# A change to a kernel

A Trainium2 kernel in raw Bass. Each change is traced through the code before it is run; then its result is given, and at the end why.

## The inputs

From the reference program:

~~~python
D_MODEL = 1024
BATCH = 1
SEQ = 256
DEPTH = 2
GRID_W = 64
CTX_LEN = 256
EPS = 1e-6
ROPE_BASE = 10000.0
QBLK = 128
HEAD_DIM = 64
SWA_HEADS = 4
SWA_KV_HEADS = 2
WINDOW = 128
DIFF_HEADS = 4
DIFF_QK_DIM = 32
DIFF_V_DIM = 64
MLA_HEADS = 4
MLA_Q_RANK = 192
MLA_KV_RANK = 128
MLA_NOPE = 64
MLA_ROPE = 32
MLA_V = 64
GDN_HEADS = 4
GDN_DK = 64
GDN_DV = 64
GDN_CONV = 5
GDN_CHUNK = 64
GDN_QKV = 2 * GDN_HEADS * GDN_DK + GDN_HEADS * GDN_DV
N_EXPERTS = 64
N_GROUPS = 8
TOPK_GROUPS = 4
TOP_K = 6
EXPERT_FF = 256
SHARED_FF = 256
ROUTED_SCALE = 2.5
MOE_BLOCK = 128
IN_SPLITS = (
    SWA_HEADS * HEAD_DIM,
    SWA_KV_HEADS * HEAD_DIM,
    SWA_KV_HEADS * HEAD_DIM,
    DIFF_HEADS * 2 * DIFF_QK_DIM,
    DIFF_HEADS * 2 * DIFF_QK_DIM,
    DIFF_HEADS * DIFF_V_DIM,
    MLA_Q_RANK,
    MLA_KV_RANK,
    MLA_ROPE,
    GDN_QKV,
    GDN_HEADS * GDN_DV,
    GDN_HEADS,
    GDN_HEADS,
    GDN_HEADS,
    GDN_HEADS,
)
IN_WIDTH = sum(IN_SPLITS)
~~~

The reference program's inputs, by name, type and shape:

~~~text
x: float32 [1, 256, 1024]
c: float32 [1, 1024]
ctx: float32 [1, 256, 1024]
c_ctx: float32 [1024]
w_ada: float32 [2, 1024, 6144]
b_ada: float32 [2, 6144]
norm1_g: float32 [2, 1024]
norm2_g: float32 [2, 1024]
w_in: float32 [2, 1024, 2672]
w_out: float32 [2, 1024, 1024]
swa_sinks: float32 [2, 4]
diff_lq1: float32 [2, 32]
diff_lk1: float32 [2, 32]
diff_lq2: float32 [2, 32]
diff_lk2: float32 [2, 32]
diff_norm_g: float32 [2, 64]
mla_q_norm_g: float32 [2, 192]
mla_kv_norm_g: float32 [2, 128]
mla_w_uq: float32 [2, 192, 384]
mla_w_ukv: float32 [2, 128, 512]
gdn_conv_w: float32 [2, 5, 768]
gdn_a_log_f: float32 [2, 4]
gdn_a_log_b: float32 [2, 4]
gdn_dt_bias_f: float32 [2, 4]
gdn_dt_bias_b: float32 [2, 4]
gdn_norm_g: float32 [2, 64]
moe_w_router: float32 [2, 1024, 64]
moe_bias: float32 [2, 64]
moe_w_gate: float32 [2, 64, 1024, 256]
moe_w_up: float32 [2, 64, 1024, 256]
moe_w_down: float32 [2, 64, 256, 1024]
shared_w_gate: float32 [2, 1024, 256]
shared_w_up: float32 [2, 1024, 256]
shared_w_down: float32 [2, 256, 1024]
final_norm_g: float32 [1024]
~~~

## The kernel

This version passes the check below. Parts that the changes do not touch are left out, as marked.

~~~python
from contextlib import ExitStack
import math
import numpy as np
import concourse.bass as bass
from concourse import mybir
from concourse.alu_op_type import AluOpType as ALU
ACT = mybir.ActivationFunctionType
AX = mybir.AxisListType
F32 = mybir.dt.float32
I32 = mybir.dt.int32
P = 128
D, KD = 1024, 1024 // P
SEQ = 256
T, NT, NLAT = 512, 4, 2
DEPTH = 2
# ... lines 16 to 20 left out
SLOT = KD * 768
# ... lines 22 to 102 left out
class Steps:
# ... lines 104 to 113 left out
    def done(self, engine, step, layer, *at, by=1):
        name = self.name(engine, step, layer)
        self.count[name] = self.count.get(name, 0) + by
        key = (engine, step, layer, *at)
        assert key not in self.seen, key
        self.seen[key] = self.count[name]
        return self.sem(name), by
    def after(self, engine, step, layer, *at):
        name = self.name(engine, step, layer)
        value = self.known[(engine, step, layer, *at)] if self.known else 1
        return self.sem(name), value
LATE = [(0, j, h) for j in range(3, 8) for h in range(2)] + [(1, j, h) for j in range(8) for h in range(2)]
def ring_chunks():
    late = [(l, 'half', 2 * j + h, 4 + k % 2) for k, (l, j, h) in enumerate(LATE)]
    first = ([(0, 'ada', j, j) for j in range(3)] + [(0, 'in', 3, 0), (0, 'in', 0, 1)] + late[:8] + [(0, 'in', 1, 0)]
             + late[8:16] + [(0, 'in', 2, 1)] + late[16:24] + [(0, 'mla', 0, 0)] + late[24:]
             + [(0, 'out', 0, 1), (0, 'out', 1, 0), (0, 'router', 0, 2), (0, 'shared', 0, 1)])
    second = [(1, 'in', 3, 0), (1, 'in', 0, 1), (1, 'in', 1, 2), (1, 'in', 2, 0), (1, 'mla', 0, 1), (1, 'out', 0, 0), (1, 'out', 1, 1),
              (1, 'router', 0, 2), (1, 'shared', 0, 0)]
# ... lines 133 to 141 left out
def build(nc, io, out, known):
    with ExitStack() as ctx:
        st = Steps(nc, ctx, known)
        done, after = st.done, st.after
        def sb(name, n, parts=P, dt=F32):
# ... lines 147 to 152 stand in the diff
        h_t = sb('h_t', KD * T)
        rows = [sb(f'rows{l}', P) for l in range(DEPTH)]
        cols = [sb(f'cols{l}', 118) for l in range(DEPTH)]
        BCW = 192 + 128 + 64 + 64 + 4 + 64 + 128 + 16
        bc = [sb(f'bc{l}', BCW) for l in range(DEPTH)]
        mod = [sb(f'mod{l}', 96) for l in range(DEPTH)]
        amp = [sb(f'amp{l}', 32) for l in range(DEPTH)]
        small = sb('small', 128)
        cond = sb('cond', KD * 32)
        flags = sb('flags', DEPTH, dt=I32)
        ARENA = 21296
        arena = sb('arena', ARENA)
        bank = [ctx.enter_context(nc.psum_tensor(f'bank{b}', [P, 512], F32)) for b in range(8)]
        def C(name):
            return cst[:, CO[name][0]:CO[name][1]]
        def area(at, *dims, parts=P, dt=None):
            n = int(np.prod(dims))
            assert at + n <= ARENA, (at, n)
            v = arena[0:parts, at:at + n]
            if dt is not None:
                v = v.bitcast(dt)
            if len(dims) == 2:
                v = v.rearrange("p (a b) -> p a b", b=dims[1])
            if len(dims) == 3:
                v = v.rearrange("p (a b c) -> p a b c", b=dims[1], c=dims[2])
            return v, at + n
        ident, ones = C('ident'), C('ones')
        xT = x_t[:].rearrange("p (c t) -> p c t", t=T)
        hT = h_t[:].rearrange("p (c t) -> p c t", t=T)
        Y = h_t[:].rearrange("p (i n) -> p i n", n=D)
# ... lines 183 to 187 left out
        DZ, at = area(0, NT, 272)
        GP, at_gdn = area(at, 6, 520)
        x_rows, _ = area(at_gdn, NT, D)
        AV, at = area(at_gdn, NT, 128)
        BV, at = area(at, NT, 256)
        QMT, at_pa = area(at, 4, T, parts=96)
        CC, _ = area(at, NT, 352)
        rstd_s, n_at = area(at, T)
        rstd_t, n_at = area(n_at, T)
        PA, at_pb = area(at_pa, NT, 384)
        QM, _ = area(at_pa, NT, 384)
        PX3, _ = area(at_pa, 3, 512)
        PB, at_qa = area(at_pb, NT, 512)
        KMT, _ = area(at_pb, 4, T, parts=96)
        DD, _ = area(at_pb, NT, 8, 64)
# ... lines 203 to 209 stand in the diff
        DSQ = ring[:, KD * 512:KD * 512 + NT * 4 * 64].rearrange("p (i n) -> p i n", n=64)
        DKT, at = area(at, 2, T)
        CV, _ = area(at, 6, T)
        PX = [PX3[:, q] for q in range(3)] + [area(at + 512, 512)[0]] + [ring[:, 2 * SLOT + 2048 + 512 * q:2 * SLOT + 2560 + 512 * q] for q in range(4)]
        CQT, at = area(at, 2, T, parts=96)
        CKT, at = area(at, T)
        KV, at = area(at, NT, 512)
# ... lines 217 to 222 stand in the diff
        RINV, at = area(at, NT, 16)
        ESINK, at = area(at, NT, 4)
        SST, at = area(at, NT, 4)
        GT, _ = area(NT * 272, NT, 768)
        at = at_gdn + 6 * T
        GQ, at = area(at, NT, 512, parts=64)
        GK, at = area(at, NT, 512, parts=64)
        at_w = at + 8 * NT * 8
        GA, at = area(ARENA - 256, NT, 8)
        GG, at = area(at, NT, 8)
        GB, at = area(at, NT, 8)
        GC, at = area(at, NT, 8)
        GN, at = area(at, NT, 8)
        GW, _ = area(at, NT * 8)
        GD, at = area(at, NT, 8)
        EG, at = area(at, NT, 8)
        EKD, at = area(at, NT, 8)
        BEG = GA
        QSQ = ring[:, 2 * SLOT:2 * SLOT + NT * 8 * 64].rearrange("p (i n) -> p i n", n=64)
        GSQ, _ = area(at_w, NT * 4, 64)
        blocks = [arena[:, q:q + 512] for q in list(range(at_gdn, at_gdn + 3072 - 511, 512)) + list(range(at_w, ARENA - 256 - 511, 512))]
        blocks += [ring[:, q:q + 512] for q in range(2 * SLOT, 3 * SLOT, 512)]
# ... lines 245 to 253 left out
        YT, _ = area(at_gdn, KD, T)
        WK, at = area(0, NT, 6)
        WS, at = area(at, NT)
        VT, at = (arena[0:NE, at:at + T], at + T)
        LST, at = (arena[0:NE, at:at + T], at + T)
        LEFT, at = area(at, 1)
        COLS = NE * (T // CAP + 1)
        KEYS, at = area(at, NE, parts=NE)
        PERM, at = area(at, NE, parts=NE)
        RANKC, at = area(at, 8, parts=NE)
        MASK, at = area(at, NT, NE)
        EID, at = area(at, NE, parts=1, dt=I32)
        CODI, at = (arena[:, at:at + COLS].bitcast(I32), at + COLS)
        TOKI, at = (arena[:, at:at + COLS].bitcast(I32), at + COLS)
        cix, at = (arena[:, at:at + 3].bitcast(I32), at + 3)
        tix, at = (arena[:, at:at + 3].bitcast(I32), at + 3)
        at_sh = at
        HR, _ = area(at_sh, NT, D)
        xg, at = area(at, 3, D)
        SH1, _ = area(at + 2 * T, 2, T)
        SH2, _ = area(at + 4 * T, 2, T)
        xgT, at = area(at, 2, D)
        sg, at = area(at, 2, FF)
        hh, at = area(at, 2, FF)
        hhT, at = area(at, 2, FF)
        extra_at, fifth_at = ARENA - SLOT, ARENA - 2 * SLOT
        assert at <= fifth_at, (at, fifth_at)
        rstd2_s, at = area(fifth_at, T)
        rstd2_t, at = area(at, T)
        LG, at = area(at, NT, 64)
        CH, at = area(at, NT, 64)
        TOP8, at = area(at, NT * 8, 8)
        GSC, at = area(at, NT, 8)
        GT8, at = area(at, NT, 8)
        GIX, at = area(at, NT, 8, dt=I32)
        GIF, at = area(at, NT, 8)
        GMK, at = area(at, NT, 8)
        OHG, at = area(at, NT * 4, 8)
        E8, at = area(at, NT, 8)
        EIX, at = area(at, NT, 8, dt=I32)
        EIF, at = area(at, NT, 8)
        OH, at = area(at, NT * 6, 64)
        OH2, at = area(at, NT * 6, 64)
        VC, at = area(at, NT, 64)
        SCORES, at = area(at, T)
        SHIFT, at = area(at, 2)
# ... lines 300 to 303 left out
        rows_at, at = area(at_sh, 12, D)
# ... lines 305 to 311 left out
        def chunk(l, kind, j=0):
            return slot(SLOT_OF[l, kind, j])
        def loaded(l, kind, j=0):
            return st.sem(f'slot{SLOT_OF[l, kind, j]}_loaded'), 48 * (TURN_OF[l, kind, j] + 1)
# ... lines 316 to 341 left out
        PIECES = [(0, 0, 384, [(PA, 0, 0, 256), (PA, 256, 256, 128)]),
# ... lines 343 to 366 left out
        def m_sem(l, name):
            return st.sem(f'{name}_{l}')
# ... lines 369 to 378 left out
        def load_rows(queue, l):
            def row(dst, n, src):
                queue.dma_start(rows[l][dst:dst + n, :], src).then_inc(*done('DMA', 'rows.all', l, dst, by=16))
# ... lines 382 to 391 left out
        def _(sp):
            def load_chunk(l, kind, j):
                before = BEFORE[l, kind, j]
                if kind == 'router':
                    sp.wait_ge(*after('DVE', 'gdn.end', l))
                elif before:
                    sp.wait_ge(*freed(*before))
                elif l > 0 and (kind, j) != ('in', 3):
                    sp.wait_ge(*after('PE', 'comb.turn', l - 1, SLOT_OF[l, kind, j] + 1))
                elif l > 0:
                    sp.wait_ge(*after('DMA', f'comb{NT - 1}.rows', 0, l - 1))
                    sp.wait_ge(m_sem(l - 1, 'down_done'), len(moe_units(l - 1)))
                v, s = chunk(l, kind, j), st.sem(f'slot{SLOT_OF[l, kind, j]}_loaded')
                def put(dst, src):
                    sp.dma_start(dst, src).then_inc(s, 16)
# ... lines 407 to 413 left out
                if kind == 'in':
                    src = io['w_in'][l].rearrange("(k p) n -> p k n", p=P)
# ... lines 416 to 439 left out
                                     'router': ('rt.logits', l, tiles(l) - 1), 'shared': ('sh.down', l, 7)}[kind])
            def load_expert(l, e, n, gu_sem, dn_sem):
# ... lines 442 to 444 left out
                sp.dma_start(gu[:, 0], w[0].rearrange("(p k) n -> p k n", k=KD)).then_inc(gu_sem, 16)
                sp.dma_start(gu[:, 1], w[1].rearrange("(p k) n -> p k n", k=KD)).then_inc(gu_sem, 16)
                sp.dma_start(dn, w[2].rearrange("(p k) n -> p k n", k=2)).then_inc(dn_sem, 16)
            def load_unit(l, u):
                unit, n0 = moe_units(l)[u], loads_of(l)[u]
                rows = [io[k][l] for k in ('moe_w_gate', 'moe_w_up', 'moe_w_down')]
                at_e = []
                for m, r in enumerate(unit):
                    n = n0 + m
                    if r < FIXED:
                        at_e.append([w[r] for w in rows])
                    else:
                        e = sp.value_load(EID[0:1, r:r + 1], min_val=0, max_val=NE - 1)
                        at_e.append([w[bass.ds(e, 1)].rearrange("o a b -> (o a) b") for w in rows])
                    gu, _ = expert_views(expert_slot(l, n))
                    if n >= SLOTS:
                        sp.wait_ge(m_sem(l, 'up_done'), unit_of(l, n - SLOTS) + 1)
                    elif n == 4:
                        sp.wait_ge(*after('DVE', 'rt.wts', l))
                    elif n > 0:
                        sp.wait_ge(*freed(l, *EXPERT_AFTER[n]))
                    else:
                        sp.wait_ge(*after('DVE', 'gdn.end', l))
                    for g in range(2):
                        sp.dma_start(gu[:, g], at_e[m][g].rearrange("(p k) n -> p k n", k=KD)).then_inc(st.sem(f'gu{n % SLOTS}_loaded'), 16)
                for m, r in enumerate(unit):
                    n = n0 + m
                    _, dn = expert_views(expert_slot(l, n))
# ... lines 473 to 478 stand in the diff
                             ).then_inc(*done('DMA', 'x.rows', 0, s, by=16))
            load_rows(sp, 0)
            for j in range(3):
# ... lines 482 to 487 stand in the diff
                    load_unit(l, u)
                n_units, rounds = len(moe_units(l)), len(more_starts(l))
                sp.wait_ge(*after('DVE', 'rt.flag', l))
                with sp.If(sp.value_load(flags[0:1, l:l + 1], min_val=0, max_val=NE * CODES) > 0):
                    with sp.Fori(0, NE) as e:
                        sp.wait_ge(m_sem(l, 'down_done'), rounds * e + n_units)
                        load_expert(l, e, 0, m_sem(l, 'more_loaded'), m_sem(l, 'more_loaded'))
                    sp.wait_ge(m_sem(l, 'down_done'), NE * rounds + n_units)
# ... lines 496 to 540 left out
        def scan_bank(l, s, d, name):
            return 4 * d + scan_order(l, d).index((s, name)) % 4
# ... lines 543 to 577 left out
        TR = ([(lambda i, h=h: PA[:, i, P * h:P * h + P], QAT[:, h], P, 64 ** -0.5)
# ... lines 579 to 584 left out
        TM = ([(lambda i, h=h: QM[:, i, 96 * h:96 * h + 96], QMT[:, h], 96, 96 ** -0.5) for h in range(4)]
# ... lines 586 to 622 left out
        def _(pe):
            def mm(o, a, b, first=True, last=True):
                return pe.matmul(o, a, b, start=first, stop=last)
            def tr(o, a):
                return pe.transpose(o, a, ident[0:a.shape[0], 0:a.shape[0]])
            def wait(*step):
                pe.wait_ge(*after(*step))
            def stay_busy(b, n):
                for _ in range(n):
                    mm(bank[b][:], ident, cst[:, 0:512])
# ... lines 633 to 637 left out
            def modulate(j, b):
# ... lines 639 to 644 left out
                last.then_inc(*done('PE', 'mod.chunk', 0, j))
            def turn_modulation(j):
                wait('DVE', 'mod.rows', 0, j)
                for m in range(6):
                    q = 2 * (6 * j + m)
                    last = mm(bank[7][:, q:q + 2], RW[:, j % 2, P * m:P * m + P], C('fold'))
                last.then_inc(*done('PE', 'mod.turn', 0, j))
            def modulate_half(k):
                lw, j, h = LATE[k]
                pe.wait_ge(*loaded(lw, 'half', 2 * j + h))
                if k >= 1:
                    wait('ACT', 'mod.rows', *LATE[k - 1])
                w = kview(chunk(lw, 'half', 2 * j + h), 384)
                for q in range(KD):
# ... lines 659 to 671 stand in the diff
            wait('DMA', 'x.rows', 0, 1)
            for c in range(KD):
                if c == 7:
                    wait('DVE', 'start.cols', 0, 0)
# ... lines 676 to 678 left out
            for l in range(DEPTH):
# ... lines 680 to 684 left out
                if l == 0:
                    for j in range(3):
                        if j >= 2:
                            wait('DVE', 'mod.rows', 0, j - 2)
                        modulate(j, 2 + 2 * (j % 2))
                        if j == 1:
                            squares_sum(0, 'norm1', T, hT)
# ... lines 692 to 704 left out
                for u in range(UNITS):
                    if u >= 4:
                        wait(evac_engine(u), 'proj.out', l, u - 4)
                    if u < 6:
# ... lines 709 to 712 left out
                        for k in range(KD):
                            if u == 0:
                                wait('ACT', 'norm1.bias', l, k)
                            last = mm(bank[u % 4][:, 0:n], w[:, k, P * u:P * u + P], hT[:, k, 0:n], k == 0, k == KD - 1)
                        last.then_inc(*done('PE', 'proj.dqkv', l, u))
                    else:
                        pi, i = divmod(u - 6, NT)
                        j, a, _, _ = PIECES[pi]
# ... lines 721 to 724 left out
                        for x, y in piece_spans(l, pi, i):
                            for k in range(KD):
                                last = mm(bank[u % 4][:, x:y], hT[:, k, P * i:P * i + P], w[:, k, a + x:a + y], k == 0, k == KD - 1)
# ... lines 728 to 748 stand in the diff
                    if 4 <= k < 8:
                        u = (24, 25, 22, 23)[k - 4]
                        wait(evac_engine(u), 'proj.out', l, u)
                    if k == 7:
                        stay_busy(3, 4 if l == 0 else 6)
# ... lines 754 to 758 left out
                    for i in range(NT):
                        last = tr(bank[(k + 4) % 8][0:r, P * i:P * i + P], src(i))
# ... lines 761 to 793 left out
                for step in range(pairs + 3):
                    for u in (2 * step, 2 * step + 1):
                        if u < 2 * pairs:
                            q, k, _ = attention_map(*unit(u))
# ... lines 798 to 825 left out
                wait('DVE', 'att.y', l, tiles(l) - 1, 1)
# ... lines 827 to 842 left out
                for s, name in PE_SCAN:
# ... lines 844 to 848 left out
                    for d in range(2):
# ... lines 850 to 859 left out
                        for h in range(4):
                            for c in range(2):
# ... lines 862 to 882 left out
                                elif name in ('sn0', 'sn1'):
# ... lines 884 to 889 left out
                                else:
                                    x, y = {'kk': (k, k), 'qk': (q, k), 'b2': ('bt', 'b'), 'b2t': ('b', 'bt'),
                                            'z1': ('b2', 'z'), 'b4': ('b2t', 'b2'), 'b4t': ('b2', 'b2t'), 'z2': ('b4', 'z'),
                                            'b8': ('b4t', 'b4'), 'z3': ('b8', 'z'), 'm': ('z', 'n'), 'mt': ('n', 'z'),
                                            'm2t': ('m', 'mt')}[name]
# ... lines 895 to 901 stand in the diff
                    if c >= 4:
                        wait(evac_engine(c), 'yt.out', l, c - 4)
                    for i in range(tiles(l)):
# ... lines 905 to 918 left out
                pe.wait_ge(*loaded(l, 'router'))
                w = kview(chunk(l, 'router')[:, 0:KD * NE], NE)
                for k in range(KD):
                    wait('ACT', 'norm2.amp', l, k)
                    strip = slice(64 * (k % 2), 64 * (k % 2) + 64)
                    last = mm(bank[4][strip, 0:n_tok], w[:, k, :], hT[:, k, 0:n_tok], k < 2, k >= KD - 2)
                last.then_inc(*done('PE', 'rt.products', l))
                for k in range(KD):
                    strip = slice(64 * (k % 2), 64 * (k % 2) + 64)
# ... lines 928 to 933 left out
                last.then_inc(*done('PE', 'rt.logits', l, tiles(l) - 1))
# ... lines 935 to 937 left out
                def shared_up(f, g, k0=0, k1=KD):
                    for k in range(k0, k1):
                        if f == g == 0:
                            wait('ACT', 'norm2.bias', l, k)
# ... lines 942 to 948 left out
                def turn_rows(i):
                    for half in range(2):
                        if i >= 2:
                            wait('ACT', 'rt.rows', l, i - 2, half)
                        for c in range(4):
                            last = tr(bank[row_bank(i, half)][:, P * c:P * c + P], hT[:, 4 * half + c, P * i:P * i + P])
                        last.then_inc(*done('PE', 'rt.rows', l, i, half))
# ... lines 956 to 963 left out
                wait('ACT', 'rt.rows', l, tiles(l) - 2, 1)
# ... lines 965 to 977 left out
                mm(bank[0][0:1, 0:NE], C('index')[0:NE], PERM).then_inc(*done('PE', 'rt.ids', l))
# ... lines 979 to 988 left out
                wait('ACT', 'rt.rows', l, tiles(l) - 1, 1)
# ... lines 990 to 1065 left out
                with pe.If(pe.value_load(flags[0:1, l:l + 1], min_val=0, max_val=NE * CODES) > 0):
# ... lines 1067 to 1070 left out
                    with pe.Fori(0, NE) as e:
                        for k in range(more):
# ... lines 1073 to 1077 left out
                            gu, _ = expert_views(expert_slot(l, 0))
# ... lines 1079 to 1092 left out
                for i in range(tiles(l)):
# ... lines 1094 to 1101 left out
                    last.then_inc(*done('PE', 'comb.turn', l, i))
# ... lines 1103 to 1106 left out
                wait('DVE', 'comb.x', l, tiles(l) - 1, KD - 1)
            stay_busy(4, 7)
            wait('DVE', 'fin.scale', 0, KD - 1)
            for i in range(NLAT):
                for half in range(2):
                    for c in range(4):
                        last = tr(bank[2 * i + half][:, P * c:P * c + P], hT[:, 4 * half + c, P * i:P * i + P])
                    last.then_inc(*done('PE', 'fin.turn', 0, i, half))
        @block.vector
        def _(dve):
            def wait(*step):
                dve.wait_ge(*after(*step))
            def copy_out(k, dst, src, factor=1.0):
                if factor == 1.0:
                    return dve.tensor_copy(dst, src)
                return dve.tensor_scalar(dst, src, factor, None, ALU.mult)
            def tt(o, a, b, op=ALU.mult):
                return dve.tensor_tensor(o, a, b, op)
            def stt(o, a, s, b, op0=ALU.mult, op1=ALU.mult):
                return dve.scalar_tensor_tensor(out=o, in0=a, scalar=s, in1=b, op0=op0, op1=op1)
            def bcast(v, *shape):
                return v.unsqueeze(len(v.shape)).broadcast_to(tuple(shape))
# ... lines 1129 to 1140 left out
            def inverse_root(l, norm, n):
                wait('ACT', norm + '.root', l)
                dve.reciprocal(v_rt[:, 0:n], v_rs[:, 0:n]).then_inc(*done('DVE', norm + '.rstd', l))
# ... lines 1144 to 1151 stand in the diff
                stt(am[:, n], md[:, 8 + 24 * n:16 + 24 * n], 1.0, bcast(cols[lw][:, 48 + 8 * n:56 + 8 * n], P, KD, 2), ALU.add, ALU.mult
                    ).then_inc(*done('DVE', 'mod.gain', lw, n))
            wait('PE', 'start.cols', 0)
            dve.tensor_copy(cols[0][:], bank[0][:, 0:118]).then_inc(*done('DVE', 'start.cols', 0, 0))
            for c in range(1, KD, 2):
                wait('PE', 'start.x', 0, c)
                dve.tensor_copy(xT[:, c], bank[(c + 1) % 8][:]).then_inc(*done('DVE', 'start.x', 0, c))
            for l in range(DEPTH):
                n_tok = P * tiles(l)
                streams = range(2) if not latent(l) else range(1)
                md = mod[l][:].rearrange("p (m g) -> p m g", g=2)
                am = amp[l][:].rearrange("p (n c g) -> p n c g", n=2, g=2)
                b = bc[l]
                if l == 0:
                    for j in range(3):
                        wait('PE', 'mod.chunk', 0, j)
                        if j >= 2:
                            wait('PE', 'mod.turn', 0, j - 2)
                        for half in range(2):
                            last = dve.tensor_copy(RW[:, j % 2, 384 * half:384 * half + 384], bank[2 + 2 * (j % 2) + half][:, 0:384])
                        last.then_inc(*done('DVE', 'mod.rows', 0, j))
# ... lines 1173 to 1175 left out
                if l == 0:
                    wait('PE', 'mod.turn', 0, 2)
                    add_bias(0, 0, 0, 18)
                    gain(0, 0)
                wait('DVE', 'mod.gain', l, 0)
                def scaled(lw, c, g):
                    q = slice(SEQ * g, SEQ * g + SEQ)
                    stt(hT[:, c, q], xT[:, c, q], mod_views(lw)[1][:, 0, c, g:g + 1], rstd_t[:, q]).then_inc(*done('DVE', 'norm1.scale', lw, c, g))
                def scaled_half(lw, g):
                    q = slice(SEQ * g, SEQ * g + SEQ)
                    wait('ACT', 'norm1.root', lw, g)
                    dve.reciprocal(rstd_t[:, q], rstd_s[:, q]).then_inc(*done('DVE', 'norm1.rstd', lw, g))
                    wait('DVE', 'norm1.rstd', lw, g)
# ... lines 1189 to 1196 left out
                wait('ACT', 'norm1.bias', l, KD - 1)
                wait('Pool', 'pad.zero', l)
                def convolve(n):
                    tap, c = divmod(n, 6)
                    src = GP[:, c].rearrange("p (g n) -> p g n", g=2)[:, :, tap:tap + 256]
# ... lines 1202 to 1210 left out
                for u in range(1, UNITS, 2):
# ... lines 1212 to 1225 left out
                    if u == 15:
                        wait('ACT', 'proj.out', l, 6)
                        wait('DVE', 'proj.out', l, 7)
                        rope(l, 'rope.a', PA[:, 0:2, :].rearrange("p i (h n) -> p i h n", n=64), 6, 64, C('cos_a'), C('sin_a'),
                             tA[:, 0:768], tB[:, 0:768])
                    if u == 17:
# ... lines 1232 to 1234 left out
                        rope(l, 'rope.b', PB[:, 0:2, :].rearrange("p i (h n) -> p i h n", n=32), 16, 32, C('cos_b'), C('sin_b'),
# ... lines 1236 to 1238 left out
                        wait('PE', 'gt.unit', l, n)
                        dve.tensor_copy(GT[:, n // 2, 512:768], bank[7][:, 0:256]).then_inc(*done('DVE', 'gt.out', l, n))
                if l == 0:
# ... lines 1242 to 1252 stand in the diff
                wait('ACT', 'proj.out', l, 22)
                wait('DVE', 'proj.out', l, 23)
                rope(l, 'rope.k', CC[:, 0:2, 320:352].rearrange("p i (h n) -> p i h n", n=32), 1, 32, C('cos_b'), C('sin_b'),
                     tA[:, 0:64], tB[:, 0:64])
                wait('DVE', 'lat.rstd', l)
                for i in range(NT):
                    for q, (a_, n_) in enumerate(((0, 192), (192, 128))):
# ... lines 1260 to 1262 left out
                for k in range(1, len(TR), 2):
                    _, dst, r, f = TR[k]
# ... lines 1265 to 1276 left out
                for k in range(1, len(TM), 2):
                    _, dst, r, f = TM[k]
# ... lines 1279 to 1283 left out
                wait('DMA', 'bc.all', l, 'gdn_dt_bias_b')
# ... lines 1285 to 1291 left out
                for step in range(pairs + 4):
                    for u in (2 * step, 2 * step + 1):
# ... lines 1294 to 1298 left out
                        src = bank[u % 4][:, 0:n_keys]
                        if m >= 4:
                            dve.tensor_reduce(NEGM[:, i, m:m + 1], src, AX.X, ALU.max, negate=True).then_inc(*done('DVE', 'att.max', l, u))
                        else:
# ... lines 1303 to 1308 left out
                            else:
                                dve.tensor_reduce(RINV[:, i, m:m + 1], src, AX.X, ALU.max).then_inc(*done('DVE', 'att.rowmax', l, u))
# ... lines 1311 to 1319 left out
                            dve.tensor_copy(PXT[:, t % 4, 0:n], bank[4 + t % 2][:, 0:n]).then_inc(*done('DVE', 'att.pt', l, t))
# ... lines 1321 to 1334 left out
                        tt(GA, ga, per_tile(b[:, 652:660]), ALU.add).then_inc(*done('DVE', 'gate.a', l))
                        wait('DVE', 'gate.a', l)
                        dve.tensor_scalar(GN, GA, -1.0, None, ALU.mult).then_inc(*done('DVE', 'gate.n', l))
                        wait('DVE', 'gate.n', l)
                        tt(GN, GN, GA, ALU.min).then_inc(*done('DVE', 'gate.min', l))
                    if step == 3:
                        wait('ACT', 'gate.beta', l)
                        dve.tensor_scalar(GB, GB, 1.0, None, ALU.add).then_inc(*done('DVE', 'gate.b1', l))
# ... lines 1343 to 1348 left out
                        stt(GG, GA, -1.0, per_tile(NEXP)).then_inc(*done('DVE', 'gate.g', l))
                        wait('DVE', 'gate.beta', l)
                        dve.tensor_scalar(GN, GB, -1.0, None, ALU.mult).then_inc(*done('DVE', 'gate.nb', l))
                        wait('ACT', 'lam.exp', l)
                        stt(lamt[:, 4:5], lamt[:, 3:4], -lam_init, lamt[:, 2:3], ALU.add, ALU.subtract).then_inc(*done('DVE', 'lam.neg', l))
                        dve.tensor_scalar(b[:, 320:384], b[:, 320:384], 1.0 - lam_init, None, ALU.mult).then_inc(*done('DVE', 'lam.gain', l))
# ... lines 1355 to 1357 left out
                        dve.tensor_reduce(GW[:, a], QSQ[:, a, :], AX.X, ALU.add).then_inc(*done('DVE', 'qk.ss', l, step - 8))
# ... lines 1359 to 1363 left out
                        dve.tensor_scalar(gw3[:, :, 0:4], gw3[:, :, 0:4], 64 ** -0.5, None, ALU.mult).then_inc(*done('DVE', 'qk.qscale', l))
# ... lines 1365 to 1390 left out
                    dve.tensor_reduce(GNS[:, 0:4 * nt], DSQ[:, 0:4 * nt, :], AX.X, ALU.add).then_inc(*done('DVE', 'dif.ss', l))
                def diff_norm():
# ... lines 1393 to 1398 left out
                    wait('DVE', 'lam.gain', l)
                    tt(yd, yd, b[:, 320:384].unsqueeze(1).unsqueeze(1).broadcast_to((P, nt, 4, 64))).then_inc(*done('DVE', 'dif.gain', l))
                wait('PE', 'gc.unit', l)
                dve.tensor_copy(GC, bank[0][:, 0:32].rearrange("p (i n) -> p i n", n=8)).then_inc(*done('DVE', 'gc.out', l))
# ... lines 1403 to 1410 left out
                    dve.tensor_copy(GK[:, n // 2, :], bank[turn_bank(n)][0:64, :]).then_inc(*done('DVE', 'gq.out', l, n))
                heads = lambda v: v.rearrange("p (h n) -> p h n", h=4)
                for s, name in DVE_SCAN:
# ... lines 1414 to 1417 left out
                    for d in range(2):
# ... lines 1419 to 1455 left out
                        elif name in ('z', 'imt'):
                            src = 'bt' if name == 'z' else 'mt'
                            wait('ACT', 'scan.' + src, l, s, d)
# ... lines 1459 to 1486 left out
                        elif name in ('sdec0', 'sdec1'):
# ... lines 1488 to 1496 left out
                            last = tt(heads(w['stmp']), heads(state(w, 2 * s + n)), bcast(EGL[half_of(n, d)][:, i, 4 * d:4 * d + 4], *over))
                        elif name in ('s0', 's1'):
                            n = int(name[-1])
                            wait('PE', 'scan.sn' + name[-1], l, s, d)
                            if (s, n) == (0, 0):
                                last = dve.tensor_copy(state(w, 1), o('sn0')[:, 0:256])
                            else:
# ... lines 1504 to 1509 stand in the diff
                wait('ACT', 'gout.root', l)
                dve.reciprocal(GNS[:, 0:4 * nt], GNS[:, 0:4 * nt]).then_inc(*done('DVE', 'gout.rstd', l))
                wait('DVE', 'gout.rstd', l)
# ... lines 1513 to 1515 left out
                tt(yg, yg, b[:, 384:448].unsqueeze(1).unsqueeze(1).broadcast_to((P, nt, 4, 64))).then_inc(*done('DVE', 'gout.gain', l))
                wait('DVE', 'gout.gain', l)
# ... lines 1518 to 1521 left out
                    dve.tensor_copy(YT[:, c, 0:n_tok], bank[c % 4][:, 0:n_tok]).then_inc(*done('DVE', 'yt.out', l, c))
                for m in range(KD):
                    wait('PE', 'out.unit', l, m)
                    for g in reversed(streams):
                        q = slice(SEQ * g, SEQ * g + SEQ)
                        stt(xT[:, m, q], bank[4 + m % 4][:, q], md[:, 16 + m, g:g + 1], xT[:, m, q], ALU.mult, ALU.add
# ... lines 1528 to 1533 left out
                dve.tensor_copy(SHIFT, bank[5][:, 0:2]).then_inc(*done('DVE', 'rt.scaled', l))
# ... lines 1535 to 1572 left out
                dve.tensor_copy(GIF[:, 0:nt], GIX[:, 0:nt]).then_inc(*done('DVE', 'rt.gfloat', l))
# ... lines 1574 to 1583 left out
                dve.tensor_scalar(GMK[:, 0:nt], GMK[:, 0:nt], -1.0, 1e30, ALU.add, ALU.mult).then_inc(*done('DVE', 'rt.gbig', l))
# ... lines 1585 to 1596 left out
                dve.tensor_copy(EIF[:, 0:nt], EIX[:, 0:nt]).then_inc(*done('DVE', 'rt.efloat', l))
# ... lines 1598 to 1603 left out
                tt(OH2[:, 0:6 * nt], OH[:, 0:6 * nt], bcast(C('codes')[:, 0:6 * nt], P, 6 * nt, NE)).then_inc(*done('DVE', 'rt.coded', l))
# ... lines 1605 to 1609 left out
                dve.tensor_scalar(MASK[:, 0:nt], VC[:, 0:nt], 0.0, None, ALU.is_gt).then_inc(*done('DVE', 'rt.mask', l))
# ... lines 1611 to 1614 left out
                dve.tensor_copy(RANKC[:, 1:2], bank[0][0:NE, NE:NE + 1]).then_inc(*done('DVE', 'rt.keys', l))
                wait('DVE', 'rt.keys', l)
                dve.tensor_scalar(KEYS, KEYS, RANKC[:, 0:1], None, ALU.is_gt).then_inc(*done('DVE', 'rt.above', l))
                wait('DVE', 'rt.above', l)
                dve.tensor_reduce(RANKC[:, 2:3], KEYS, AX.X, ALU.add).then_inc(*done('DVE', 'rt.rank', l))
                wait('DVE', 'rt.rank', l)
                dve.tensor_scalar(PERM, C('experts')[0:NE], RANKC[:, 2:3], None, ALU.is_equal).then_inc(*done('DVE', 'rt.perm', l))
# ... lines 1622 to 1626 left out
                dve.tensor_scalar(LEFT[0:NE], RANKC[:, 4:5], 0.0, None, ALU.max).then_inc(*done('DVE', 'rt.left', l))
                wait('PE', 'rt.vt', l)
                dve.tensor_copy(VT[:, 0:n_tok], bank[1][0:NE, 0:n_tok]).then_inc(*done('DVE', 'rt.vtout', l))
                wait('DVE', 'rt.vtout', l)
                wait('PE', 'rt.ids', l)
                dve.tensor_copy(EID, bank[0][0:1, 0:NE]).then_inc(*done('DVE', 'rt.ids', l))
# ... lines 1633 to 1704 left out
                def weigh(i):
                    wait('DMA', f'comb{i}.rows', 0, l)
# ... lines 1707 to 1712 left out
                def add_rows(i):
                    wait('PE', 'comb.turn', l, i)
# ... lines 1715 to 1723 left out
                if not latent(l):
                    wait('PE', 'comb.turn', l, nt - 1)
# ... lines 1726 to 1728 left out
            for c in range(KD):
                stt(hT[:, c, 0:SEQ], xT[:, c, 0:SEQ], cols[0][:, 64 + c:65 + c], rstd2_t[:, 0:SEQ]).then_inc(*done('DVE', 'fin.scale', 0, c))
            for i in range(NLAT):
                wait('PE', 'fin.turn', 0, i, 0)
                dve.tensor_copy(HR[:, i, 0:512], bank[2 * i][:]).then_inc(*done('DVE', 'fin.rows', 0, i, 0))
        @block.scalar
        def _(act):
            def wait(*step):
                act.wait_ge(*after(*step))
# ... lines 1738 to 1745 left out
            def root(l, norm, n, dst):
                wait('PE', norm + '.sum', l)
                func(dst[:, 0:n], bank[6][:, 0:n], ACT.Sqrt, bias=eps, scale=1.0 / D).then_inc(*done('ACT', norm + '.root', l))
# ... lines 1749 to 1752 left out
            def half_root(l, g):
                wait('PE', 'norm1.sum', l, 2 * g + 1)
                q = slice(SEQ * g, SEQ * g + SEQ)
                func(rstd_s[:, q], bank[2][:, q], ACT.Sqrt, bias=eps, scale=1.0 / D).then_inc(*done('ACT', 'norm1.root', l, g))
            wait('DVE', 'start.cols', 0, 0)
            wait('Pool', 'start.cond', 0)
            func(SC[:, :, 0:2], cols[0][:, 72:88].rearrange("p (g k) -> p k g", g=2), ACT.Silu).then_inc(*done('ACT', 'start.sc', 0))
# ... lines 1760 to 1762 left out
            for l in range(DEPTH):
                n_tok, nt = P * tiles(l), tiles(l)
                streams = range(2) if not latent(l) else range(1)
                md = mod[l][:].rearrange("p (m g) -> p m g", g=2)
# ... lines 1767 to 1774 left out
                for n in range(2 * KD):
# ... lines 1776 to 1778 left out
                    last = func(hT[:, c, q], hT[:, c, q], ACT.Identity, bias=md[:, c, g:g + 1])
                    if g == 1:
                        last.then_inc(*done('ACT', 'norm1.bias', l, c))
                wait('Pool', 'pad.zero', l)
                wait('DVE', 'norm1.scale', l, KD - 1, 1)
                for u in range(UNITS):
# ... lines 1785 to 1793 left out
                            last = copy_out(GP[:, u].rearrange("p (g n) -> p g n", g=2)[:, 0:g, 2:258],
                                            bank[u % 4][:, 0:SEQ * g].rearrange("p (g n) -> p g n", g=g))
                        last.then_inc(*done('ACT', 'proj.out', l, u))
# ... lines 1797 to 1806 stand in the diff
                            func(CV[:, c], CV[:, c], ACT.Silu).then_inc(*done('ACT', 'conv.silu', l, c))
                    if u >= 18 and u % 2 == 0:
                        n = u - 18
# ... lines 1810 to 1813 left out
                for i in range(NT):
                    for q, (a_, n_) in enumerate(((0, 192), (192, 128))):
# ... lines 1816 to 1819 left out
                func(SST[:, :, 2], SST[:, :, 0], ACT.Sqrt, bias=eps, scale=1.0 / 192)
                func(SST[:, :, 3], SST[:, :, 1], ACT.Sqrt, bias=eps, scale=1.0 / 128).then_inc(*done('ACT', 'lat.root', l))
                for k in range(0, len(TR), 2):
                    _, dst, r, f = TR[k]
# ... lines 1824 to 1832 left out
                for k in range(0, len(TM), 2):
                    _, dst, r, f = TM[k]
# ... lines 1835 to 1840 left out
                for step in range(pairs + 2):
# ... lines 1842 to 1848 left out
                    for u in (2 * step, 2 * step + 1):
# ... lines 1850 to 1858 left out
                        src = PX[u % 8] if m < 4 and i < NLAT else bank[u % 4][:, 0:n]
# ... lines 1860 to 1862 left out
                    if step == 2:
# ... lines 1864 to 1870 left out
                        func(GG, GG, ACT.Ln, bias=one).then_inc(*done('ACT', 'gate.ln', l))
# ... lines 1872 to 1875 left out
                    if step == 10:
                        wait('DVE', 'qk.ss', l, 1)
                        func(GW, GW, ACT.Sqrt, bias=eps).then_inc(*done('ACT', 'qk.root', l))
# ... lines 1879 to 1890 left out
                for s, name in ACT_SCAN:
# ... lines 1892 to 1895 left out
                    if (s, name) == (3, 'dec'):
                        wait('DVE', 'dif.ss', l)
                        func(GNS[:, 0:4 * nt], GNS[:, 0:4 * nt], ACT.Sqrt, bias=eps, scale=1.0 / 64).then_inc(*done('ACT', 'dif.root', l))
# ... lines 1899 to 1921 left out
                func(GNS[:, 0:4 * nt], GNS[:, 0:4 * nt], ACT.Sqrt, bias=eps, scale=1.0 / 64).then_inc(*done('ACT', 'gout.root', l))
# ... lines 1923 to 1934 left out
                def shift(c):
# ... lines 1936 to 1939 left out
                    last.then_inc(*done('ACT', 'norm2.bias', l, c))
# ... lines 1941 to 1945 left out
                for i in range(nt):
                    for half in range(2):
                        wait('PE', 'rt.rows', l, i, half)
                        copy_out(HR[:, i, 512 * half:512 * half + 512], bank[row_bank(i, half)][:]).then_inc(*done('ACT', 'rt.rows', l, i, half))
                    wait('ACT', 'rt.rows', l, i, 1)
                    act.dma_start(h2_rows[P * i:P * i + P, :], HR[:, i, :]).then_inc(*done('DMA', f'h2row{i % 2}.out', l, i, by=16))
# ... lines 1952 to 1981 left out
                def weigh_first(i):
                    wait('DMA', f'comb{i}.rows', 0, l)
                    if i >= 2:
                        wait('PE', 'comb.turn', l, i - 2)
                    copy_out(YC[:, i % 2, :], YR[i][:, 0, :], WK[:, i, 0:1]).then_inc(*done('ACT', 'rt.first', l, i))
                y_k = y_rows.rearrange("(t e) n -> t e n", e=8)
                for i in range(nt):
# ... lines 1989 to 1991 left out
                    act.dma_start(YR[i], y_k[P * i:P * i + P, 0:TOPK, :]).then_inc(*done('DMA', f'comb{i}.rows', 0, l, by=16))
# ... lines 1993 to 2007 left out
            wait('DVE', 'comb.x', DEPTH - 1, NLAT - 1, KD - 1)
            wait('PE', 'fin.sum', 0, 1)
            func(rstd2_s[:, 0:SEQ], bank[2][:, 0:SEQ], ACT.Sqrt, bias=eps, scale=1.0 / D).then_inc(*done('ACT', 'fin.root', 0))
            for i in range(NLAT):
                wait('PE', 'fin.turn', 0, i, 1)
                copy_out(HR[:, i, 512:1024], bank[2 * i + 1][:]).then_inc(*done('ACT', 'fin.rows', 0, i, 1))
                wait('ACT', 'fin.rows', 0, i, 1)
                wait('DVE', 'fin.rows', 0, i, 0)
                act.dma_start(out[0, P * i:P * i + P, :], HR[:, i, :]).then_inc(*done('DMA', 'result.out', 0, i, by=16))
            wait('DMA', 'result.out', 0, NLAT - 1)
        @block.gpsimd
        def _(pool):
            def wait(*step):
                pool.wait_ge(*after(*step))
            def tt(o, a, b, op=ALU.mult):
                return pool.tensor_tensor(o, a, b, op)
            def load_vectors(l):
                q = 0
                for name in ('mla_q_norm_g', 'mla_kv_norm_g', 'diff_norm_g', 'gdn_norm_g', 'swa_sinks', 'moe_bias',
                             'diff_lq1', 'diff_lq2', 'diff_lk1', 'diff_lk2',
                             'gdn_a_log_f', 'gdn_a_log_b', 'gdn_dt_bias_f', 'gdn_dt_bias_b'):
                    src = io[name][l:l + 1, :]
                    n = src.shape[1]
                    pool.dma_start(bc[l][:, q:q + n], io[name][l].partition_broadcast(P)
                                 ).then_inc(*done('DMA', 'bc.all', l, name, by=16))
# ... lines 2033 to 2040 left out
            for l in range(DEPTH):
                n_tok = P * tiles(l)
                if l > 0:
                    wait('DVE', 'comb.x', l - 1, NT - 1, KD - 1)
                    pool.memset(GP, 0.0).then_inc(*done('Pool', 'pad.zero', l))
# ... lines 2046 to 2051 stand in the diff
                                 ).then_inc(*done('Pool', 'kf.rope', l))
                wait('DVE', 'qk.qscale', l)
                qk = GT[:, :, 0:512].rearrange("p i (h n) -> p i h n", n=64)
                tt(qk, qk, GW.rearrange("p (i h) -> p i h", h=8).unsqueeze(3).broadcast_to((P, NT, 8, 64))).then_inc(*done('Pool', 'kf.norm', l))
# ... lines 2056 to 2058 left out
                for s, name in POOL_SCAN:
                    for d in range(2):
# ... lines 2061 to 2067 left out
                        if name == 'cum':
# ... lines 2069 to 2072 left out
                            last = tt(heads(w['cum']), C('le_c' if d == 0 else 'ge_c').unsqueeze(1).broadcast_to((P, 4, 64)),
# ... lines 2074 to 2110 left out
                wait('DMA', 'h2row0.out', l, tiles(l) - 2)
                wait('DMA', 'h2row1.out', l, tiles(l) - 1)
# ... lines 2113 to 2171 left out
def program(nc, arrays, known):
    io = {n: nc.dram_tensor('in_' + n, a.shape, F32, kind="ExternalInput").ap() for n, a in arrays.items()}
# ... lines 2174 to 2185 left out
~~~

## The check

Each version is built for the chip and then run in the instruction-level simulator with its race detector on. The run must end, and the outputs must be finite and agree with the reference within bounds. A version can fail by a data race, a semaphore race, a deadlock, NaN or inf, wrong values, a read of memory that it has not written, or a refusal by the build. The simulator fills memory that was never written with NaN and refuses most reads of bytes that still belong to an earlier tile.

## Change 1, to the kernel above

~~~diff
--- before.py
+++ after.py
@@ -147,6 +147,7 @@
             return ctx.enter_context(nc.sbuf_tensor(name, [parts, n], dt))
         h2_rows = nc.dram_tensor('h2_rows', (T, D), F32).ap()
         y_rows = nc.dram_tensor('y_rows', (CODES, D), F32).ap()
+        mod_rows = nc.dram_tensor('mod_rows', (DEPTH * P, 6 * D), F32).ap()
         cst = sb('cst', NC)
         ring = sb('ring', RING * SLOT)
         x_t = sb('x_t', KD * T)
@@ -203,7 +204,6 @@
         QAT, at = area(at_qa, 2, T)
         KAT, at = area(at, T)
         RW, _ = area(at + T, 2, 768)
-        RWH, _ = area(at + T, 4, 384)
         DQT, at = area(at, 2, T)
         tA, t_at = area(at_qa, 1024)
         tB, t_at = area(t_at, 1024)
@@ -217,6 +217,11 @@
         at_kf = at
         KF, at = area(at_kf, NT * 4, 96)
         PXT, _ = area(at_kf, 4, 512)
+        RWH, _ = area(at_kf, 4, 384)
+        MOD_FROM = (18, 0)
+        MOD_COLS = (96, 0)
+        MODR = [ring[0:2 * (48 - m0), SLOT + 4096 + 512 * q:SLOT + 4608 + 512 * q].rearrange("p (s n) -> p s n", n=P)
+                for q, m0 in enumerate(MOD_FROM)]
         SM, at = area(at, 512)
         NEGM, at = area(at, NT, 16)
         SUMS, at = area(at, NT, 16)
@@ -473,6 +478,14 @@
                     if n >= SLOTS:
                         sp.wait_ge(m_sem(l, 'down_done'), unit_of(l, n - SLOTS) + 1)
                     sp.dma_start(dn, at_e[m][2].rearrange("(p k) n -> p k n", k=2)).then_inc(st.sem(f'dn{n % SLOTS}_loaded'), 16)
+            def load_modulation():
+                for k in range(len(LATE) - 4, len(LATE)):
+                    sp.wait_ge(*after('DMA', f'modrow{k % 4}.out', 0, k))
+                for lw in range(DEPTH):
+                    n = 48 - MOD_FROM[lw]
+                    src = mod_rows[P * lw:P * lw + P].rearrange("(s r) (m n) -> r m s n", r=32, n=P)
+                    for g in range(2):
+                        sp.dma_start(MODR[lw][g * n:g * n + n], src[g, MOD_FROM[lw]:48]).then_inc(*done('DMA', 'modturn.rows', 0, lw, g, by=16))
             sp.dma_start(cst[:], io['cst']).then_inc(*done('DMA', 'cst.all', 0, by=16))
             for s, name in enumerate(('x', 'ctx')):
                 sp.dma_start(x_rows[:, 2 * s:2 * s + 2, :], io[name][0].rearrange("(i p) n -> p i n", p=P)
@@ -482,6 +495,8 @@
                 load_chunk(0, 'ada', j)
             for l in range(DEPTH):
                 for lw, kind, j, _ in ring_chunks()[l][3 if l == 0 else 0:]:
+                    if (lw, kind) == (0, 'router'):
+                        load_modulation()
                     load_chunk(lw, kind, j)
                 sp.wait_ge(*after('DVE', 'rt.ids', l))
                 for u in range(len(moe_units(l))):
@@ -659,13 +674,12 @@
                     rows4 = slice(32 * (q % 4), 32 * (q % 4) + 32)
                     last = mm(bank[4][rows4, 0:384], SC[:, q, :], w[:, q, :], q < 4, q >= 4)
                 last.then_inc(*done('PE', 'mod.half', lw, j, h))
-            def turn_half(k):
-                lw, j, h = LATE[k]
-                wait('ACT', 'mod.rows', lw, j, h)
-                for m in range(3):
-                    q = 112 * lw + 2 * (6 * j + 3 * h + m)
-                    last = mm(bank[6][:, q:q + 2], RWH[:, k % 4, P * m:P * m + P], C('fold'))
-                last.then_inc(*done('PE', 'mod.turn', lw, j, h))
+            def turn_late(lw):
+                wait('DMA', 'modturn.rows', 0, DEPTH - 1, 1)
+                n, o = 2 * (48 - MOD_FROM[lw]), bank[scan_bank(0, 3, 1, 'sn0')]
+                for strip in range(4):
+                    last = mm(o[:, MOD_COLS[lw]:MOD_COLS[lw] + n], MODR[lw][:, strip, :], ident[0:n, 0:n], strip == 0, strip == 3)
+                last.then_inc(*done('PE', 'mod.late', lw))
             wait('DMA', 'cst.all', 0)
             wait('DMA', 'rows.all', 0, 88)
             tr(bank[0][:, 0:118], rows[0][0:118, :]).then_inc(*done('PE', 'start.cols', 0))
@@ -728,21 +742,20 @@
                         last.then_inc(*done('PE', 'proj.unit', l, pi, i))
                     if l == 0:
                         modulate_half(u)
-                        if u >= 1:
-                            turn_half(u - 1)
                     if 16 <= u < 24:
                         turn_gdn(u - 16)
                 if l == 0:
-                    turn_half(len(LATE) - 1)
                     wait('DMA', 'rows.all', 1, 88)
                     tr(bank[6][:, 384:502], rows[1][0:118, :]).then_inc(*done('PE', 'start.cols', 1))
                 for k, (src, _, r, _) in enumerate(TR):
                     if k == 0:
                         wait('DVE', 'rope.a.sum', l)
+                        if l == 0:
+                            wait('ACT', 'mod.rows', *LATE[-1])
                     if k == 1:
                         wait('ACT', 'gt.out', l, 6)
                     if k == 2 and l == 0:
-                        wait('DVE', 'mod.bias', 1, 1)
+                        wait('DVE', 'start.cols', 0, 1)
                     if k == 3:
                         wait('DVE', 'rope.b.sum', l)
                         wait('DVE', 'gt.out', l, 7)
@@ -895,7 +908,10 @@
                                     x, y = (v if not isinstance(v, str) else w[v][a, b] for v in (x, y))
                                     last = mm(o[a, b], x, y)
                         last.then_inc(*done('PE', 'scan.' + name, l, s, d))
-                stay_busy(scan_bank(l, 3, 0, 'sn0'), 9 if l == 0 else 7)
+                if l == 0:
+                    for lw in range(DEPTH):
+                        turn_late(lw)
+                stay_busy(scan_bank(l, 3, 0, 'sn0'), 6 if l == 0 else 7)
                 wait('DVE', 'gdn.end', l)
                 wait('DVE', 'dif.gain', l)
                 for c in range(KD):
@@ -1144,8 +1160,12 @@
                 wait('DVE', norm + '.rstd', l)
             def add_bias(lw, part, m0, m1):
                 md = mod_views(lw)[0]
-                tt(md[:, m0:m1], bank[7 if part == 0 else 6][:, 112 * lw + 2 * m0:112 * lw + 2 * m1].rearrange("p (m g) -> p m g", g=2),
-                   bcast(cols[lw][:, m0:m1], P, m1 - m0, 2), ALU.add).then_inc(*done('DVE', 'mod.bias', lw, part))
+                if part == 0:
+                    src = bank[7][:, 2 * m0:2 * m1].rearrange("p (m g) -> p m g", g=2)
+                else:
+                    wait('PE', 'mod.late', DEPTH - 1)
+                    src = bank[scan_bank(0, 3, 1, 'sn0')][:, MOD_COLS[lw]:MOD_COLS[lw] + 2 * (m1 - m0)].rearrange("p (g m) -> p m g", g=2)
+                tt(md[:, m0:m1], src, bcast(cols[lw][:, m0:m1], P, m1 - m0, 2), ALU.add).then_inc(*done('DVE', 'mod.bias', lw, part))
                 wait('DVE', 'mod.bias', lw, part)
             def gain(lw, n):
                 md, am = mod_views(lw)
@@ -1242,11 +1262,6 @@
                     wait('PE', 'start.cols', 1)
                     dve.tensor_copy(cols[1][:], bank[6][:, 384:502]).then_inc(*done('DVE', 'start.cols', 0, 1))
                     wait('DVE', 'start.cols', 0, 1)
-                    add_bias(0, 1, 18, 48)
-                    gain(0, 1)
-                    add_bias(1, 1, 0, 48)
-                    gain(1, 0)
-                    gain(1, 1)
                 wait('ACT', 'lat.root', l)
                 dve.reciprocal(SST[:, :, 2:4], SST[:, :, 2:4]).then_inc(*done('DVE', 'lat.rstd', l))
                 wait('DVE', 'rope.b.sum', l)
@@ -1504,6 +1519,12 @@
                                 wait('DVE', 'scan.sdec' + name[-1], l, s, d)
                                 last = tt(state(w, 2 * s + n + 1), o('sn' + name[-1])[:, 0:256], w['stmp'], ALU.add)
                         last.then_inc(*done(*step))
+                if l == 0:
+                    add_bias(0, 1, 18, 48)
+                    gain(0, 1)
+                    add_bias(1, 1, 0, 48)
+                    gain(1, 0)
+                    gain(1, 1)
                 yg = Y[:, 0:nt, 768:1024].rearrange("p i (h n) -> p i h n", n=64)
                 wait('ACT', 'gout.sq', l)
                 dve.tensor_reduce(GNS[:, 0:4 * nt], GSQ[:, 0:4 * nt, :], AX.X, ALU.add).then_inc(*done('DVE', 'gout.ss', l))
@@ -1797,10 +1818,12 @@
                     if l == 0:
                         wait('PE', 'mod.half', *LATE[u])
                         if u >= 4:
-                            wait('PE', 'mod.turn', *LATE[u - 4])
-                        else:
-                            wait('PE', 'mod.turn', 0, 2)
+                            wait('DMA', f'modrow{u % 4}.out', 0, u - 4)
                         copy_out(RWH[:, u % 4, :], bank[4][:, 0:384]).then_inc(*done('ACT', 'mod.rows', *LATE[u]))
+                        lw, j, h = LATE[u]
+                        wait('ACT', 'mod.rows', *LATE[u])
+                        act.dma_start(mod_rows[P * lw:P * lw + P, 768 * j + 384 * h:768 * j + 384 * h + 384], RWH[:, u % 4, :]
+                                      ).then_inc(*done('DMA', f'modrow{u % 4}.out', 0, u, by=16))
                     if u == 14:
                         for c in range(6):
                             wait('DVE', 'conv.tap', l, 4, c)
@@ -2046,6 +2069,9 @@
                 for v in range(4, 8):
                     wait(evac_engine(v), 'up.out', l, v)
                 wait('DVE', 'rope.k.sum', l)
+                if l == 0:
+                    for k in range(len(LATE) - 4, len(LATE)):
+                        wait('DMA', f'modrow{k % 4}.out', 0, k)
                 kf = KF.rearrange("p (i h) n -> p i h n", h=4)
                 pool.tensor_copy(KF[:, :, 0:64], KV.rearrange("p i (h n) -> p (i h) n", n=128)[:, :, 0:64]).then_inc(*done('Pool', 'kf.own', l))
                 pool.tensor_copy(kf[:, :, :, 64:96], CC[:, :, 320:352].unsqueeze(2).broadcast_to((P, NT, 4, 32))
~~~

### Trace

1. The hunks in order.
 - A DRAM tensor `mod_rows` of (256, 6144) is added.
 - `RWH` moves from the `RW` area to `at_kf`. `MODR` views are added in ring slot 1.
 - SP gains `load_modulation`, called before the layer 0 router chunk.
 - On PE, `turn_half` (bank 6) becomes `turn_late`, which writes the bank of `sn0`, d = 1. The TR waits change and `stay_busy` goes from 9 to 6.
 - On DVE, `add_bias` part 1 reads that bank, and the five calls of `add_bias` and `gain` move to after the scan.
 - ACT stores each `RWH` buffer by DMA on `modrow0..3.out`.
 - Pool waits for the last four stores before writing `KF`.

2. Arena addresses, in floats. `DZ` 1088 and `GP` 3120 give `at_gdn` = 4208. `AV` and `BV` end at 5744, and `QMT` ends at `at_pa` = 7792. `PA` ends at 9328, and `PB` ends at `at_qa` = 11376. QAT, KAT, DQT and DKT end at 14960. CQT, CKT and KV end at `at_kf` = 18544. `RWH` is then 18544..20080. `CV` is 14960..18032, `tA`/`tB` end at 13424, `x_rows` ends at 8304 and `RW` is 13424..14960. None meets `RWH`, so the removed ACT wait on `mod.turn 0, 2` guarded only the old overlap.

3. Later writers of 18544..20080. `KF` covers exactly this range. Pool now waits `modrow{k % 4}.out` for k = 22..25 first. `KV` ends at 18544 and `SM` starts at 20080. `PXT` holds attention transposes, which follow use of `KF`. The scratch of the latent squares lies in left-out lines and is not judged.

4. ACT ring of four. `LATE` has 10 + 16 = 26 entries. At u = 0 the code waits `mod.half`, copies, waits its own `mod.rows` and stores. At u = 4 it waits for `modrow0.out` at 16 before rewriting buffer 0. At u = 25 it waits for u = 21 on `modrow1.out`. Each semaphore has at most one DMA in flight, so its partial increments cannot be mistaken. Final values are 7·16 for modrow0 and modrow1, and 6·16 for modrow2 and modrow3. The Trainium skill's DMA page says only the full increment means landed data, and every wait uses a full one.

5. DRAM contents. Unit (lw, j, h) writes columns 768j + 384h .. +384, which are chunks 6j + 3h + 0..2. For lw = 0, j starts at 3, so column 2304 = 18·128 is the first written, and `MOD_FROM[0]` is 18. For lw = 1 all 48 chunks are written. Bank 4's four 32-row strips cover all 128 rows. No unwritten byte is read.

6. Read back. `(s r) (m n) -> r m s n` with r = 32 gives `[32, 48, 4, 128]`. `src[g, m0:48]` is [30, 4, 128] or [48, 4, 128], and the destination has the same shape at partitions g·n. The last dim is contiguous and partitions come from dim 0. SP waits for k = 22..25 first, and each implies its predecessors through ACT's waits. The four loads share `modturn.rows`, and the only wait printed is for the last value, 64, the full total. No intermediate value is used.

7. Does `MODR` meet ring data? It occupies floats 4096..5120 of slot 1, and SLOT = 6144. The previous occupant is ('in', 2). SP waited for its release before loading ('out', 0) there, earlier in the same SP stream. An output half of 1024 rows by 512 columns takes 8·512 = 4096 floats. That load body is left out, though `DSQ` sits at the same offset in slot 0 beside ('out', 1). `blocks`, `PX` and `QSQ` use slot 2. The shared chunk overwrites slot 1 only after the output units, which PE issues after `turn_late`. The skill's TensorE page has matmuls complete in program order, so that release covers the `MODR` reads.

8. Can SP block? The router load waits for `gdn.end`, which DVE signals after `add_bias`, which needs `mod.late`, which needs `modturn.rows`. If `load_modulation` followed the router this would cycle. It is called ahead of `load_chunk`, when `(lw, kind) == (0, 'router')`. Its predecessors need only modulation, projection and MLA releases from PE. No cycle arises.

9. `turn_late` arithmetic. lhsT is [60 or 96, 128] and rhs is `ident[0:n, 0:n]`, both starting at partition 0. The output is [128, n], summed over the four strips, as `fold` did. Column g·n + (m − m0) matches `p (g m) -> p m g`. lw = 0 uses columns 96..156 and lw = 1 uses 0..96. The second group's start clears the bank's written bits, but the first group is already complete and its data stays.

10. Is that bank free? It last held `sn0` of s = 3, d = 1, read by DVE in `s0`. PE shows no explicit wait before `turn_late`. The half 1 output of the chunk needs the state made by `s0`, so PE's later scan matmul for d = 1 should have waited for it. The scan lists and their waits are left out. The following `stay_busy` already writes the d = 0 `sn0` bank without a further wait, but d = 1 has its own four banks, so this closes by data dependence, not by a printed line.

11. After writing, DVE waits `('PE', 'mod.late', 1)`, covering both groups. PE's filler then targets a bank in 0..3. PE waits for `gdn.end`, beyond `add_bias` in DVE order, before output units reuse banks 4..7. No collision there.

12. Removed PE waits. `turn_half(25)` had waited for `mod.rows` of the last unit, and TR k = 0 writes bank 4. It now has `wait('ACT', 'mod.rows', *LATE[-1])`. TR k = 2 writes bank 6, read by the `cols[1]` copy, and now waits `('DVE', 'start.cols', 0, 1)`. The transpose into bank 6 follows the norm's root read through the `norm1.bias` chain.

13. Later consumers. `md` 0:18 still comes from bank 7 early. Columns 18.. are first used by `gain(0, 1)` and then by the output stage, `stt(... md[:, 16 + m, g:g + 1] ...)`, after the scan. `gain(1, 0)` precedes layer 1's norm. `cols[1]` was copied earlier.

14. Semaphores. About five DMA names and two PE keys are added while one key goes. The naming code is left out, so the total cannot be formed.

15. Weighing. Shapes, indices, DMA counts and the SP order are consistent. The riskiest access is `turn_late` writing the `sn0` bank, closed by the dependence of the second half-chunk on `s0`. Next comes `RWH` under `KF`, closed by Pool's `modrow` waits. The forecast is a pass.

Verdict before the run: it passes the check (chance of passing: 83 in 100).

### Result

The version passed the check. It also gave the right result on a Trainium2 chip.

## Why change 1 passed

A near version failed with a data race:

~~~text
PsumBankConflict: PSUM bank conflict (core 0): DVE READ(bank7) and the earlier PE WRITE(bank7) both use PSUM bank 7, partitions 0-31, and nothing orders them: the earlier instruction is PE instruction #2625 and engine DVE is only synchronized with PE instructions through #2621.
Prior Instruction I-6262 :  PE Matmult out=[dt.float32@bank7_set:[[512, 128], [1, 96]]] in=[dt.float32@cst_set:[[2653, 96], [1, 96]], dt.float32@ring_set+11136:[[18432, 96], [1, 128]]] start_tensor_calc=False stop_tensor_calc=True tile_size=(128, 128) tile_position=(0, 0)  update:S[PE_mod_1]++1
[cut]
~~~

From that version to this one:

~~~diff
--- before.py
+++ after.py
@@ -1164,5 +1164,5 @@
                     src = bank[7][:, 2 * m0:2 * m1].rearrange("p (m g) -> p m g", g=2)
                 else:
-                    wait('PE', 'mod.late', lw)
+                    wait('PE', 'mod.late', DEPTH - 1)
                     src = bank[scan_bank(0, 3, 1, 'sn0')][:, MOD_COLS[lw]:MOD_COLS[lw] + 2 * (m1 - m0)].rearrange("p (g m) -> p m g", g=2)
                 tt(md[:, m0:m1], src, bcast(cols[lw][:, m0:m1], P, m1 - m0, 2), ALU.add).then_inc(*done('DVE', 'mod.bias', lw, part))
~~~

The easiest place to break is the PSUM bank that both late groups share. `turn_late(0)` writes columns 96 to 155 and `turn_late(1)` then writes columns 0 to 95 of `bank[scan_bank(0, 3, 1, 'sn0')]`, which the message shows to be bank 7. `add_bias(0, 1, 18, 48)` reads only the first group, so waiting for that group alone looks enough.

The near version did so with `wait('PE', 'mod.late', lw)`. Its message names the write: 96 columns from bank offset 0, ring offset 11136 = 6144 + 4608 + 3·128. That is strip 3 of `MODR[1]`, PE instruction #2625. DVE was synchronized only through #2621, the end of the first group four matmuls earlier. The DVE read is likely that of `add_bias` for `lw` = 0.

The columns are disjoint, but the rule goes by bank: the message reports a bank conflict, and the Trainium skill's PSUM page says a TensorE write and a VectorE read of one bank and quadrant at once collide even at disjoint columns. Here `wait('PE', 'mod.late', DEPTH - 1)` waits for #2625. By the skill's TensorE page matmuls complete in program order, so both groups are finished before DVE reads. The filler that follows goes to the d = 0 side, banks 0 to 3.

The trace in hindsight. The forecast was right. Step 11 decided it: DVE waits for `mod.late` of layer 1, "covering both groups", with the filler in a bank in 0..3. It did not spell out that waiting for group 0 alone would collide despite disjoint columns.

Step 14 is false in "while one key goes": `turn_half` recorded 26 `mod.turn` keys, one for each entry of `LATE`.

Steps 7, 8, 10, 11 and 12 rested partly on left-out lines: the chunk load bodies and releases, the scan waits, the place of `gdn.end`, and the chain before bank 6. Step 10 inferred a wait before `turn_late`. The passing run settles these doubts for the simulator, and the semaphore total for the build; the chip run gave the right result.

To carry over. When two matmul groups are packed into disjoint columns of one PSUM bank and quadrant and another engine reads the first, check that the reader waits for the last write to the whole bank, not only for the group it reads, unless the second group itself waits for the read.
